# A change to a kernel

A Trainium2 kernel in Tile for eight cores. Each change is traced through the code before it is run; then its result is given, and at the end why.

## The inputs

From the reference program:

~~~python
D_MODEL = 2048
BATCH = 1
SEQ = 512
DEPTH = 1
GRID_W = 64
HEAD_DIM = 128
N_Q_HEADS = 8
N_KV_HEADS = 2
Q_PER_KV = N_Q_HEADS // N_KV_HEADS
ATTN_W = N_Q_HEADS * HEAD_DIM
KV_W = N_KV_HEADS * HEAD_DIM
ROPE_THETA = 10000.0
Q_BLOCK = 128
HYENA_W = D_MODEL - ATTN_W
HYENA_GROUPS = 8
HYENA_ORDER = 2
SHORT_TAPS = 3
FILTER_EMB = 33
FILTER_HIDDEN = 64
DECAY_TARGET = 1e-2
FAST_DECAY_PCT = 0.3
SLOW_DECAY_PCT = 1.5
IN_W = (HYENA_ORDER + 1) * HYENA_W + ATTN_W + 2 * KV_W + 2 * D_MODEL
D_FF = -(-8 * D_MODEL // (3 * 256)) * 256
EPS = 1e-6
kernel_name = "hybrid_hyena_gqa_gated_encoder"
_drawn_inputs = setup_float32
def setup_float32(seed: int = 0) -> dict:
    key = jax.random.key(0)
    ks = jax.random.split(key, 32)
    f32 = jnp.float32
    def dense(k, shape, fan_in):
        return jax.random.normal(k, (DEPTH,) + shape, f32) * (fan_in ** -0.5)
    def gain(k, n):
        return 1.0 + 0.05 * jax.random.normal(k, (DEPTH, n), f32)
    def small(k, shape):
        return 0.01 * jax.random.normal(k, (DEPTH,) + shape, f32)
    return {
        "x": jax.random.normal(ks[0], (BATCH, SEQ, D_MODEL), f32),
        "mix_norm_g": gain(ks[1], D_MODEL),
        "w_in": dense(ks[2], (D_MODEL, IN_W), D_MODEL),
        "b_gate": small(ks[3], (2 * D_MODEL,)),
        "hy_conv_w": dense(ks[4], (SHORT_TAPS, (HYENA_ORDER + 1) * HYENA_W), SHORT_TAPS),
        "hy_conv_b": small(ks[5], ((HYENA_ORDER + 1) * HYENA_W,)),
        "flt_w1": dense(ks[6], (FILTER_EMB, FILTER_HIDDEN), FILTER_EMB),
        "flt_b1": small(ks[7], (FILTER_HIDDEN,)),
        "flt_w2": dense(ks[8], (FILTER_HIDDEN, FILTER_HIDDEN), FILTER_HIDDEN),
        "flt_b2": small(ks[9], (FILTER_HIDDEN,)),
        "flt_w3": dense(ks[10], (FILTER_HIDDEN, FILTER_HIDDEN), FILTER_HIDDEN),
        "flt_b3": small(ks[11], (FILTER_HIDDEN,)),
        "flt_w4": dense(ks[12], (FILTER_HIDDEN, 2 * HYENA_W), FILTER_HIDDEN),
        "flt_freq": gain(ks[13], FILTER_HIDDEN),
        "hy_bias": jax.random.normal(ks[14], (DEPTH, HYENA_W), f32),
        "q_norm_g": gain(ks[15], HEAD_DIM),
        "k_norm_g": gain(ks[16], HEAD_DIM),
        "w_br_hyena": dense(ks[17], (HYENA_W, D_MODEL), HYENA_W),
        "w_br_attn": dense(ks[18], (ATTN_W, D_MODEL), ATTN_W),
        "w_out": dense(ks[19], (D_MODEL, D_MODEL), D_MODEL),
        "ffn_norm_g": gain(ks[20], D_MODEL),
        "w_ffn_gate": dense(ks[21], (D_MODEL, D_FF), D_MODEL),
        "w_ffn_up": dense(ks[22], (D_MODEL, D_FF), D_MODEL),
        "w_ffn_down": dense(ks[23], (D_FF, D_MODEL), D_FF),
    }
def setup_float32(seed=0):
    import zlib
    import numpy as np
    out = dict(_drawn_inputs(seed))
    spreads = {}
    factors = {'b_gate': 22.102,
     'hy_conv_b': 6.436,
     'flt_b1': 8.0,
     'flt_b2': 8.0,
     'flt_b3': 8.0,
     'flt_freq': 8.0,
     'q_norm_g': 8.0,
     'k_norm_g': 8.0}
    for name, (base, spread) in spreads.items():
        noise = np.random.default_rng([zlib.crc32(name.encode()), seed]).standard_normal(out[name].shape)
        drawn = base * np.exp(spread * noise) if base else spread * noise
        out[name] = __import__('jax').numpy.asarray(drawn.astype(out[name].dtype))
    for name, factor in factors.items():
        out[name] = (out[name] * factor).astype(out[name].dtype)
    return out
def setup_inputs():
    return {k: jnp.asarray(v).astype(jnp.bfloat16) for k, v in setup_float32(0).items()}
~~~

## The kernel

This version passes the check below. Parts that the changes do not touch are left out, as marked.

~~~python
import contextlib
import math
import numpy as np
import ml_dtypes
import concourse.bass as bass
from concourse import mybir
BF = mybir.dt.bfloat16
FH = mybir.dt.float16
F32 = mybir.dt.float32
ACT = mybir.ActivationFunctionType
OP = mybir.AluOpType
AX = mybir.AxisListType
ALL8 = ("core_a", "core_b", "hbm")
EPS = 1e-6
def input_shard_spec():
    return {
        "w_br_hyena": (None, None, ALL8),
        "w_br_attn": (None, None, ALL8),
        "w_out": (None, None, ALL8),
# ... lines 20 to 22 left out
        "ffn_norm_g": (None, ALL8),
        "hy_bias": (None, ALL8),
    }
def _tables():
    n = 512
    f = np.arange(n) + 0.5
    t = np.arange(n)
    w4 = 2 * np.pi * np.outer(t + 0.5, f) / 1024.0
    wk = 2 * np.pi * np.outer(t, f) / 1024.0
    def mat(a):
        return a.reshape(4, 128, n).transpose(1, 0, 2)
    dft = np.stack([mat(np.cos(w4)), mat(np.sin(w4)), mat(np.cos(wk)), mat(np.sin(wk))], axis=1)
    dft = np.ascontiguousarray(dft).astype(ml_dtypes.bfloat16)
    pos = np.arange(n, dtype=np.float64)
    tt = pos / (n - 1)
    fb = np.linspace(1e-4, 15, 16)
    ang = (2.0 * math.pi * pos / n)[:, None] * fb[None, :]
    z = np.concatenate([tt[:, None], np.cos(ang), -np.sin(ang)], axis=-1)
    zT = np.ascontiguousarray(z.T).astype(np.float32)
    maxd = math.log(1e-2) / 0.3
    mind = math.log(1e-2) / 1.5
    deltas = np.abs(np.linspace(mind, maxd, 1024))
    dec = np.exp(-tt[:, None] * deltas[None, :])
    decb = dec.copy()
    decb[0] = 0.0
    d2 = np.stack([dec, decb], axis=1)
    d2 = d2.reshape(4, 128, 2, 8, 128).transpose(3, 1, 0, 2, 4)
    d2 = np.ascontiguousarray(d2).astype(ml_dtypes.bfloat16)
    inv = 10000.0 ** (-np.arange(0, 64, 2) / 64.0)
    row = np.repeat(np.arange(8), 64)
    col = np.tile(np.arange(64), 8)
    ar = row[:, None] * inv[None]
    ac = col[:, None] * inv[None]
    C = np.concatenate([np.cos(ar), np.cos(ar), np.cos(ac), np.cos(ac)], -1)
    S = np.concatenate([-np.sin(ar), np.sin(ar), -np.sin(ac), np.sin(ac)], -1)
    rope = np.stack([C.reshape(4, 128, 128).transpose(1, 0, 2), S.reshape(4, 128, 128).transpose(1, 0, 2)], axis=1)
    tab = np.concatenate([np.eye(128), rope.reshape(128, -1)], axis=1)
    tab = np.ascontiguousarray(tab).astype(np.float16)
    return dft, zT, d2, tab
def kernel(tc, ins, outs):
    nc = tc.nc
    V, S, G, T = nc.vector, nc.scalar, nc.gpsimd, nc.tensor
    out = outs[0]
    pid = nc.partition_id()
    dft_np, zT_np, dec_np, tab_np = _tables()
# ... lines 68 to 73 stand in the diff
    GR = [list(range(8))]
    es = contextlib.ExitStack()
    with es:
        P = es.enter_context(tc.sbuf_pool(name="persist", bufs=1))
        psM = es.enter_context(tc.psum_pool(name="psM", bufs=4))
        psA = es.enter_context(tc.psum_pool(name="psA", bufs=4))
        xgE = [P.tile([128, 8, 2, 256], BF, name=f"xgE{h}") for h in range(2)]
        ssE = [P.tile([128, 8, 2], F32, name=f"ssE{h}") for h in range(2)]
        tab = P.tile([128, 1152], FH, name="tab")
        idh = tab[:, 0:128]
        rope = tab[:, 128:1152].rearrange("p (m t d) -> p m t d", m=2, t=4)
        idf = P.tile([128, 128], F32, name="idf")
        idb = P.tile([128, 128], BF, name="idb")
        ones_b = P.tile([128, 1], BF, name="ones_b")
        ones_f = P.tile([128, 128], F32, name="ones_f")
        xoT = P.tile([128, 2, 512], BF, name="xoT")
        bg = P.tile([128, 4], F32, name="bg")
        gf = P.tile([128, 2], F32, name="gf")
        cc = es.enter_context(contextlib.ExitStack())
        A = cc.enter_context(tc.sbuf_pool(name="phase1", bufs=1))
        hT = A.tile([128, 16, 512], FH, name="hT")
        wkv = A.tile([128, 16, 64], BF, name="wkv")
        sA = A.tile([128, 16, 256], BF, name="sA")
        sB = A.tile([128, 16, 256], BF, name="sB")
        wq = sB[:, :, 128:256]
        wh = [sB[:, :, 0:128], sA[:, :, 128:256], sA[:, :, 0:128]]
        wg = [A.tile([128, 16, 256], BF, name=f"wg{g}") for g in range(2)]
        dft = A.tile([128, 2, 4, 512], BF, name="dft")
        kvr = A.tile([128, 4, 64], FH, name="kvr")
        wbh = A.tile([128, 8, 256], BF, name="wbh")
        wba = A.tile([128, 8, 256], BF, name="wba")
        wo = A.tile([128, 16, 256], BF, name="wo")
        yhE = A.tile([128, 8, 512], BF, name="yhE")
        yaE = A.tile([128, 8, 512], BF, name="yaE")
        mE = [A.tile([128, 8, 2, 256], BF, name=f"mE{h}") for h in range(2)]
        thg = A.tile([128, 4, 512], BF, name="thg")
        yh = A.tile([128, 512], BF, name="yh")
# ... lines 111 to 118 stand in the diff
        colx = contextlib.ExitStack()
        col = colx.enter_context(
            tc.collective(
                replica_groups=GR,
                shared_outs=[h3E[:], kvE[:], yhE[:], yaE[:], mE[0][:], mE[1][:], xgE[0][:], xgE[1][:], ssE[0][:], ssE[1][:]],
                sems=11,
            )
        )
        def gather(c, dst, src, sem, pat="R p f -> S p R f", wait=True):
            inc = c.remote_dma_broadcast_einops(dst, src, remote_sem=sem, repeat=pat)
            if wait:
                c.wait_inc(sem, inc, acquire=[dst])
            return inc
# ... lines 132 to 214 stand in the diff
        cwb = A.tile([128, 3, 3], BF, name="cwb")
        cbb = A.tile([128, 3], BF, name="cbb")
# ... lines 217 to 317 stand in the diff
            V.tensor_tensor(t0[:], src[:], tab[:, 0], OP.mult)
            sv = src[:].rearrange("p t (a s d) -> p (t a) s d", a=2, s=2)
            tv = tab[:, 1].rearrange("p t (a s d) -> p (t a) s d", a=2, s=2)
            ov = t1[:].rearrange("p t (a s d) -> p (t a) s d", a=2, s=2)
            for s in range(2):
                V.tensor_tensor(ov[:, :, s], sv[:, :, 1 - s], tv[:, :, s], OP.mult)
            V.tensor_tensor(dst[:], t0[:], t1[:], OP.add)
        rq = W.tile([128, 4], F32, name="rq")
        V.tensor_scalar(rq[:], qsq[:], 1.0 / 128, EPS, OP.mult, OP.add)
        G.tensor_tensor(rq[:], rq[:], pw[:, 0:4], OP.pow)
        qr = W.tile([128, 4, 128], FH, name="qr")
        rope_apply(qs, rt[:, 0], qr, "q")
        V.tensor_scalar(rq[:], rq[:], 128.0**-0.5, None, OP.mult)
        g2 = V.snap((pid // 4) * 2) if hasattr(V, "snap") else (pid // 4) * 2
        ko = W.tile([128, 4, 128], FH, name="ko")
        vo = W.tile([128, 4, 128], FH, name="vo")
        V.tensor_copy(ko[:].rearrange("p t (r d) -> p r t d", r=2), kvE[:, bass.ds(g2, 2)])
        V.tensor_copy(vo[:].rearrange("p t (r d) -> p r t d", r=2), kvE[:, bass.ds(g2 + 4, 2)])
        ksq = W.tile([128, 4], F32, name="ksq")
        for t4 in range(4):
            S.activation(jq[:], ko[:, t4], ACT.Square, accum_out=ksq[:, t4 : t4 + 1])
        V.tensor_scalar(ksq[:], ksq[:], 1.0 / 128, EPS, OP.mult, OP.add)
        G.tensor_tensor(ksq[:], ksq[:], pw[:, 0:4], OP.pow)
        kn = ko
        for t4 in range(4):
            V.tensor_scalar(kn[:, t4], ko[:, t4], ksq[:, t4 : t4 + 1], None, OP.mult)
        kro = W.tile([128, 4, 128], FH, name="kro")
        rope_apply(kn, rt[:, 1], kro, "k")
        qT = W.tile([128, 512], FH, name="qT")
        kT = W.tile([128, 512], FH, name="kT")
        for src, dst, eng in ((qr, qT, S), (kro, kT, V)):
            pt = psA.tile([128, 4, 128], FH, name="ptq", tag="aux")
            for t4 in range(4):
                T.transpose(pt[:, t4], src[:, t4], idh)
            if eng is S:
# ... lines 353 to 408 stand in the diff
        for m in range(2):
            pU = psA.tile([128, 4, 128], F32, name="pU", tag="aux")
            for fc in range(4):
                for t4 in range(4):
                    T.matmul(pU[:, fc], dft[:, m, t4, fc * 128 : (fc + 1) * 128], zt[:, t4], start=t4 == 0, stop=t4 == 3)
            if m == 0:
                S.copy(U[:, m], pU[:])
            else:
                V.tensor_copy(U[:, m], pU[:])
        t0 = dkv[:, 4]
        t1 = dkv[:, 5]
        t2 = dkv[:, 6]
        t3 = dkv[:, 7]
        V.tensor_tensor(t0, U[:, 0], Kf[:, 0], OP.mult)
        V.tensor_tensor(t1, U[:, 1], Kf[:, 1], OP.mult)
        V.tensor_tensor(Yf[:, 0], t0, t1, OP.add)
        V.tensor_tensor(t2, U[:, 1], Kf[:, 0], OP.mult)
        V.tensor_tensor(t3, U[:, 0], Kf[:, 1], OP.mult)
        V.tensor_tensor(Yf[:, 1], t2, t3, OP.subtract)
        pC = psA.tile([128, 512], F32, name="pC", tag="aux")
        for m in range(2):
            for fc in range(4):
                T.matmul(pC[:], Yf[:, m, fc], dft[:, m, fc], start=(m == 0 and fc == 0), stop=(m == 1 and fc == 3))
        bz = W.tile([128, 512], F32, name="ac")
        V.tensor_scalar(bz[:], z[:], hb[:], None, OP.mult)
# ... lines 434 to 446 stand in the diff
            for c in range(2):
                pa = psM.tile([128, 256], F32, name="pa", tag="mm")
                for k in range(8):
                    T.matmul(pa[:], wba[:, k, c * 128 : (c + 1) * 128], yaE[:, k, ts_], start=k == 0, stop=k == 7)
# ... lines 451 to 459 stand in the diff
        R2 = [P.tile([128, 256], F32, name=f"R2{h}") for h in range(2)]
        for hf in range(2):
            ts_ = slice(hf * 256, hf * 256 + 256)
            xg = P.tile([128, 2, 256], BF, name=f"xg{hf}")
            sqs = []
            pss = psA.tile([128, 2], F32, name="pss", tag="aux")
            for c in range(2):
                po = psM.tile([128, 256], F32, name="po", tag="mm")
                for k in range(16):
                    T.matmul(po[:], wo[:, k, c * 128 : (c + 1) * 128], mE[hf][:, k // 2, k % 2], start=k == 0, stop=k == 15)
                x1 = P.tile([128, 256], F32, name=f"x1{c}")
                V.scalar_tensor_tensor(x1[:], po[:], 0.5, xoT[:, c, ts_], OP.mult, OP.add)
                S.activation(xg[:, c], x1[:], ACT.Copy, scale=gf[:, c : c + 1])
                sq = P.tile([128, 256], BF, name=f"sq{c}")
                S.activation(sq[:], x1[:], ACT.Square)
                sqs.append(sq)
                V.tensor_copy(x1h[:, c, ts_], x1[:])
                V.tensor_tensor(x1l[:, c, ts_], x1[:], x1h[:, c, ts_], OP.subtract)
            for b in range(2):
                for c in range(2):
                    T.matmul(
                        pss[:, b : b + 1], sqs[c][:, b * 128 : b * 128 + 128], ones_b[:], start=c == 0, stop=c == 1
# ... lines 482 to 484 left out
            i1 = gather(col, xgE[hf][:], xg[:], col.sems[5 + hf], "R p c f -> S p R c f", wait=False)
            i2 = gather(col, ssE[hf][:], sso[:], col.sems[5 + hf], "R p f -> S p R f", wait=False)
            col.wait_inc(col.sems[5 + hf], i1 + i2, acquire=[xgE[hf][:], ssE[hf][:]])
        colx.close()
        B = es.enter_context(tc.sbuf_pool(name="phase2", bufs=1, reuse_waits="tile"))
        wd = B.tile([128, 44, 256], BF, name="wd")
        gt = A.tile([128, 16, 512], BF, name="hT")
        gw = [A.tile([128, 16, 256], BF, name="sA"), A.tile([128, 16, 256], BF, name="wg0"), gt[:, :, 0:256]]
        uw = [A.tile([128, 16, 256], BF, name="sB"), A.tile([128, 16, 256], BF, name="wg1"), gt[:, :, 256:384]]
        hid = [
            [A.tile([128, 8, 2, 256], BF, name=n) for n in ("yhE", "yaE")],
            [A.tile([128, 8, 2, 256], BF, name=n) for n in ("mE0", "mE1")],
        ]
        hid[0].append(A.tile([128, 8, 1, 256], BF, name="wbh"))
        hid[1].append(A.tile([128, 8, 1, 256], BF, name="wba"))
        hmx = [B.tile([128, 9, 256], BF, name=f"hmx{h}") for h in range(2)]
        oE = [A.tile([128, 2, 8, 256], BF, name=n) for n in ("dft", "wo")]
        wgv = ins["w_ffn_gate"][0].rearrange("(k p) c -> p k c", p=128)
        wuv = ins["w_ffn_up"][0].rearrange("(k p) c -> p k c", p=128)
# ... lines 504 to 509 left out
        wdv = ins["w_ffn_down"][0].rearrange("(r q) c -> r q c", r=8)
        for r in range(8):
            nc.sync.dma_start(wd[:, r * 5 : r * 5 + 5], wdv[r, 0:640].rearrange("(c p) n -> p c n", p=128))
        for s in range(2):
            nc.sync.dma_start(
                wd[s * 64 : s * 64 + 64, 40:44],
                ins["w_ffn_down"][0].rearrange("(j s q) c -> s q j c", j=4, s=2)[s, 640:704],
            )
        c2 = es.enter_context(
            tc.collective(
                replica_groups=GR,
                shared_outs=[t[:] for t in hid[0] + hid[1] + hmx + oE],
                sems=11,
            )
        )
        def norm_scale(hf):
            rs = B.tile([128, 4], F32, name=f"rs{hf}")
# ... lines 527 to 533 stand in the diff
                T.matmul(pR[:, b], ones_f[:], dg[:, b], start=True, stop=True)
            V.tensor_copy(R2[hf][:], pR[:].rearrange("p b t -> p (b t)"))
        def proj(w, lo, hf):
            p = psM.tile([128, 256], F32, name="pf2", tag="mm")
            for k in range(16):
                T.matmul(p[:], w[:, k, lo : lo + 128], xgE[hf][:, k // 2, k % 2], start=k == 0, stop=k == 15)
            return p
        ho = [A.tile([128, 8, 256], BF, name=n) for n in ("kvE", "thg")]
        def pair(c, hf):
            p = proj(gw[c // 2], (c % 2) * 128, hf)
            t = B.tile([128, 256], F32, name=f"ft{c % 2}")
            V.tensor_tensor(t[:], p[:], R2[hf][:], OP.mult)
            s = B.tile([128, 256], F32, name=f"fs{c % 2}")
            S.activation(s[:], t[:], ACT.Silu)
            p = proj(uw[c // 2], (c % 2) * 128, hf)
            u = B.tile([128, 256], F32, name=f"fu{c % 2}")
            V.tensor_tensor(u[:], p[:], R2[hf][:], OP.mult)
# ... lines 551 to 565 stand in the diff
                if j == 0 and hf == 1:
                    norm_scale(1)
                sem = c2.sems[3 * hf + j]
                pair(2 * j, hf)
                if j < 2:
                    pair(2 * j + 1, hf)
                    gather(c2, hid[hf][j][:], ho[hf][:, 2 * j : 2 * j + 2], sem, "R p c f -> S p R c f")
                else:
                    mixed(hf)
                    i1 = gather(c2, hid[hf][2][:], ho[hf][:, 4:5], sem, "R p c f -> S p R c f", wait=False)
                    i2 = gather(c2, hmx[hf][0:64, 1:9], ho[hf][0:64, 5], sem, "R p f -> S p R f", wait=False)
                    i3 = gather(c2, hmx[hf][64:128, 0:8], ho[hf][64:128, 5], sem, "R p f -> S p R f", wait=False)
                    c2.wait_inc(sem, i1 + i2 + i3, acquire=[hid[hf][2][:], hmx[hf][:]])
        def down(hf, b, lo, n, oo):
            tl = slice(b * 128, b * 128 + 128)
            tg = slice(hf * 256 + b * 128, hf * 256 + b * 128 + 128)
            p = psM.tile([128, n], F32, name="pd", tag="mm")
            cs = slice(lo, lo + n)
            first = True
            for c in range(5):
                for r in range(8):
                    T.matmul(p[:], hid[hf][c // 2][:, r, c % 2, tl], wd[:, r * 5 + c, cs], start=first, stop=False)
                    first = False
            for j in range(4):
                T.matmul(p[:], hmx[hf][:, 2 * j + 1, tl], wd[:, 40 + j, cs], start=False, stop=False)
            for c in range(n // 128):
                for q, src in enumerate((x1h, x1l)):
                    T.matmul(
                        p[:, c * 128 : c * 128 + 128],
                        src[:, lo // 128 + c, tg],
                        idb[:],
# ... lines 597 to 600 left out
        for hf in range(2):
            for b in range(2):
                oo = B.tile([128, 256], BF, name=f"oo{b}")
                ns = 2 if hf == 1 and b == 1 else 1
                w = 256 // ns
                dst = oE[hf][:, b]
                for q in range(ns):
                    down(hf, b, q * w, w, oo)
                    gather(
                        c2,
                        dst[:, :, q * w : q * w + w],
                        oo[:, q * w : q * w + w],
                        c2.sems[6 + hf * 2 + b + q],
                        "R p c -> S p R c",
                    )
                t0 = hf * 256 + b * 128
                nc.sync.dma_start(out[0, t0 : t0 + 128, :].rearrange("p (r c) -> p r c", r=8), dst)
~~~

## The check

Each version is built for the chip and then run in the instruction-level simulator with its race detector on. The run must end, and the outputs must be finite and agree with the reference within bounds. A version can fail by a data race, a semaphore race, a deadlock, NaN or inf, wrong values, a read of memory that it has not written, or a refusal by the build. The simulator fills memory that was never written with NaN and refuses most reads of bytes that still belong to an earlier tile. Tile gives a tile its slot at its first write; tiles of one tag take their slots in the order in which the code first writes them, while other ready work may be reordered; a deadlock over slots is found when the kernel is built. The race detector takes semaphore waits and drains, with what follows from them, as order. Queue order serves between TensorE's matmuls and transposes, except in the row-tile case below; on another engine it does not order a compute instruction's write after an earlier compute instruction's read, whatever the distance. It also counts as data races, when nothing orders them, two engines on one PSUM bank and 32-partition quadrant, reads included; two matmuls from different row tiles of one tiling mode into one bank and quadrant; and two Pool instructions in which different Q7 cores both read or both write the same 16 partitions, the cores being counted from each operand's start partition. A wait on an engine's compute instruction covers its earlier compute instructions. Most reads of SBUF or PSUM bytes last written under another tensor's name are refused, padding included.

## Change 1, to the kernel above

~~~diff
--- before.py
+++ after.py
@@ -68,6 +68,7 @@
     dft_d = nc.inline_tensor(dft_np, name="dft_tab")
     zT_d = nc.inline_tensor(zT_np, name="z_tab")
     dec_d = nc.inline_tensor(dec_np, name="dec_tab")
+    id_b = nc.inline_tensor(np.eye(128).astype(ml_dtypes.bfloat16), name="id_b")
     tab_d = nc.inline_tensor(tab_np, name="half_tab")
     x = ins["x"][0]
     w_in = ins["w_in"][0]
@@ -111,8 +112,6 @@
         ya = A.tile([128, 512], BF, name="ya")
         qs = A.tile([128, 4, 128], FH, name="qs")
         qsq = A.tile([128, 4], F32, name="qsq")
-        m0 = A.tile([128, 256], F32, name="m0")
-        m1 = A.tile([128, 256], F32, name="m1")
         mo = [A.tile([128, 2, 256], BF, name=f"mo{h}") for h in range(2)]
         kvE = A.tile([128, 8, 4, 64], FH, name="kvE")
         h3E = A.tile([64, 8, 64], BF, name="h3E")
@@ -132,83 +131,19 @@
         St = tc.sbuf_pool(name="stage", bufs=1)
         St_ = St.__enter__()
         xs = [St_.tile([128, 2048], BF, name=f"xs{i}") for i in range(4)]
-        xn = [St_.tile([128, 2048], FH, name=f"xn{i}") for i in range(4)]
+        sqj = St_.tile([128, 2048], BF, name="sqj")
         def wcols(lo, n):
             return w_in[:, bass.ds(lo, n)].rearrange("(k p) c -> p k c", p=128)
+        ET = mybir.EngineType
+        early = tc.manual_schedule(engines={ET.SP, ET.Pool, ET.Activation, ET.DVE})
+        early.__enter__()
         pw = P.tile([128, 4], F32, name="pw")
         gx = A.tile([128, 16], BF, name="gx")
-        S.dma_start(gx[:], ins["mix_norm_g"][0].rearrange("(k p) -> p k", p=128))
-        S.dma_start(tab[:], tab_d[:, :])
         zT = A.tile([33, 64], F32, name="zT")
-        S.dma_start(zT[:], zT_d[:, bass.ds(pid * 64, 64)])
         w1b = A.tile([33, 64], BF, name="w1b")
         w23b = A.tile([64, 2, 64], BF, name="w23b")
         w4b = A.tile([64, 2, 128], BF, name="w4b")
         fv = A.tile([64, 4], BF, name="fv")
-        S.dma_start(w1b[:], ins["flt_w1"][0])
-        nc.sync.dma_start(xs[0][:], x[0:128, :])
-        nc.sync.dma_start(wkv[:], wcols(4096 + pid * 64, 64))
-        nc.sync.dma_start(xs[1][:], x[128:256, :])
-        nc.sync.dma_start(xs[2][:], x[256:384, :])
-        nc.sync.dma_start(xs[3][:], x[384:512, :])
-        nc.sync.dma_start(wq, wcols(3072 + pid * 128, 128))
-        for g in (2, 1):
-            nc.sync.dma_start(wh[g], wcols(g * 1024 + pid * 128, 128))
-        nc.sync.dma_start(dft[:], dft_d[:, 0:2])
-        nc.sync.dma_start(wh[0], wcols(pid * 128, 128))
-        for j, nm in enumerate(["flt_b1", "flt_b2", "flt_b3", "flt_freq"]):
-            G.dma_start(fv[:, j : j + 1], ins[nm][0].rearrange("(p o) -> p o", o=1))
-        G.dma_start(w23b[:, 0], ins["flt_w2"][0])
-        G.dma_start(w23b[:, 1], ins["flt_w3"][0])
-        G.memset(pw[:], -0.5)
-        def late_loads():
-            G.dma_start(w4b[:], ins["flt_w4"][0].rearrange("k (j c) -> k j c", j=2)[:, :, bass.ds(pid * 128, 128)])
-            G.dma_start(gqk[:, 0], ins["q_norm_g"][0:1, :].to_broadcast([128, 128]))
-            G.dma_start(gqk[:, 1], ins["k_norm_g"][0:1, :].to_broadcast([128, 128]))
-            for g in range(3):
-                G.dma_start(cwb[:, g], ins["hy_conv_w"][0][:, bass.ds(g * 1024 + pid * 128, 128)].rearrange("j c -> c j"))
-                G.dma_start(cbb[:, g : g + 1], ins["hy_conv_b"][0:1, bass.ds(g * 1024 + pid * 128, 128)].rearrange("o c -> c o"))
-            G.dma_start(hbb[:], ins["hy_bias"].rearrange("o c -> c o"))
-            for g in range(2):
-                G.dma_start(
-                    bgb[:, 2 * g : 2 * g + 2],
-                    ins["b_gate"][0:1, bass.ds(g * 2048 + pid * 256, 256)].rearrange("o (c p) -> p (o c)", p=128),
-                )
-            G.dma_start(gfb[:], ins["ffn_norm_g"].rearrange("o (c p) -> p (o c)", p=128))
-            G.tensor_copy(cw[:], cwb[:])
-            G.tensor_copy(cb[:], cbb[:])
-            G.tensor_copy(hb[:], hbb[:])
-            G.tensor_copy(gf[:], gfb[:])
-            G.tensor_scalar(bg[:], bgb[:], 0.5, None, OP.mult)
-            for i in range(2):
-                gv = gqk[:, i].rearrange("p (a s d) -> p a s d", a=2, s=2)
-                pv = gsw[:, i].rearrange("p (a s d) -> p a s d", a=2, s=2)
-                for q in range(2):
-                    V.tensor_copy(pv[:, :, q], gv[:, :, 1 - q])
-                V.tensor_tensor(rt[:, i, 0], rope[:, 0], gqk[:, i].unsqueeze(1).to_broadcast([128, 4, 128]), OP.mult)
-                V.tensor_tensor(rt[:, i, 1], rope[:, 1], gsw[:, i].unsqueeze(1).to_broadcast([128, 4, 128]), OP.mult)
-        def filter_mlp():
-            w1 = A.tile([33, 64], F32, name="w1")
-            w23 = A.tile([64, 2, 64], F32, name="w23")
-            fvf = A.tile([64, 4], F32, name="fvf")
-            fsc = A.tile([64, 1], F32, name="fsc")
-            V.tensor_copy(w1[:], w1b[:])
-            V.tensor_copy(w23[:], w23b[:])
-            V.tensor_copy(fvf[:], fv[:])
-            V.tensor_scalar(fsc[:], fvf[:, 3:4], 1.0 / (2.0 * math.pi), None, OP.mult)
-            h = zT
-            MAG = 12582912.0
-            for l in range(3):
-                pf = psA.tile([64, 64], F32, name="pf", tag="aux")
-                T.matmul(pf[:], w1[:] if l == 0 else w23[:, l - 1], h[:], start=True, stop=True)
-                v = A.tile([64, 64], F32, name=f"fv{l}")
-                n = A.tile([64, 64], F32, name=f"fn{l}")
-                V.tensor_scalar(v[:], pf[:], fvf[:, l : l + 1], fsc[:], OP.add, OP.mult)
-                V.tensor_scalar(n[:], v[:], MAG, -MAG, OP.add, OP.add)
-                V.tensor_tensor(v[:], v[:], n[:], OP.subtract)
-                h = A.tile([64, 64], BF if l == 2 else F32, name=f"fh{l}")
-                S.activation(h[:], v[:], ACT.Sin, scale=6.283185)
-            gather(col, h3E[:], h[:], col.sems[7])
         gqk = A.tile([128, 2, 128], BF, name="gqk")
         gsw = A.tile([128, 2, 128], BF, name="gsw")
         rt = A.tile([128, 2, 2, 4, 128], FH, name="rt")
@@ -217,101 +152,158 @@
         hbb = A.tile([128, 1], BF, name="hbb")
         bgb = A.tile([128, 4], BF, name="bgb")
         gfb = A.tile([128, 2], BF, name="gfb")
+        for i in range(4):
+            nc.sync.dma_start(xs[i][:], x[i * 128 : i * 128 + 128, :])
+        nc.sync.dma_start(wq, wcols(3072 + pid * 128, 128))
+        for g in (2, 1):
+            nc.sync.dma_start(wh[g], wcols(g * 1024 + pid * 128, 128))
+        nc.sync.dma_start(wkv[:], wcols(4096 + pid * 64, 64))
+        nc.sync.dma_start(dft[:], dft_d[:, 0:2])
+        nc.sync.dma_start(wh[0], wcols(pid * 128, 128))
+        S.dma_start(idb[:], id_b[:, :])
+        S.dma_start(gx[:], ins["mix_norm_g"][0].rearrange("(k p) -> p k", p=128))
+        S.dma_start(zT[:], zT_d[:, bass.ds(pid * 64, 64)])
+        S.dma_start(w1b[:], ins["flt_w1"][0])
+        for j, nm in enumerate(["flt_b1", "flt_b2", "flt_b3", "flt_freq"]):
+            G.dma_start(fv[:, j : j + 1], ins[nm][0].rearrange("(p o) -> p o", o=1))
+        G.dma_start(w23b[:, 0], ins["flt_w2"][0])
+        G.dma_start(w23b[:, 1], ins["flt_w3"][0])
+        G.memset(pw[:], -0.5)
+        G.memset(ones_b[:], 1.0)
+        G.memset(ones_f[:], 1.0)
+        for g in range(3):
+            G.dma_start(cwb[:, g], ins["hy_conv_w"][0][:, bass.ds(g * 1024 + pid * 128, 128)].rearrange("j c -> c j"))
+        G.dma_start(
+            cbb[:], ins["hy_conv_b"][0].rearrange("(g c) -> g c", g=3)[:, bass.ds(pid * 128, 128)].rearrange("g c -> c g")
+        )
         cw = A.tile([128, 3, 3], F32, name="cw")
         cb = A.tile([128, 3], F32, name="cb")
         hb = A.tile([128, 1], F32, name="hb")
         gxf = A.tile([128, 16], F32, name="gxf")
+        w1 = A.tile([33, 64], F32, name="w1")
+        w23 = A.tile([64, 2, 64], F32, name="w23")
+        fvf = A.tile([64, 4], F32, name="fvf")
+        fsc = A.tile([64, 1], F32, name="fsc")
+        st = A.tile([128, 4], F32, name="st")
+        r1 = A.tile([128, 4], F32, name="r1")
+        jq = A.tile([128, 128], BF, name="jq")
+        Rb = A.tile([128, 512], F32, name="Rb")
         V.tensor_copy(gxf[:], gx[:])
-        st = A.tile([128, 4, 4], F32, name="st")
-        jq = A.tile([128, 128], BF, name="jq")
+        MAG = 12582912.0
+        mlp_h = [zT]
+        def mlp(l):
+            pf = psA.tile([64, 64], F32, name="pf", tag="aux")
+            T.matmul(pf[:], w1[:] if l == 0 else w23[:, l - 1], mlp_h[0][:], start=True, stop=True)
+            v = A.tile([64, 64], F32, name=f"fv{l}")
+            n = A.tile([64, 64], F32, name=f"fn{l}")
+            V.tensor_scalar(v[:], pf[:], fvf[:, l : l + 1], fsc[:], OP.add, OP.mult)
+            V.tensor_scalar(n[:], v[:], MAG, -MAG, OP.add, OP.add)
+            V.tensor_tensor(v[:], v[:], n[:], OP.subtract)
+            h = A.tile([64, 64], BF if l == 2 else F32, name=f"fh{l}")
+            S.activation(h[:], v[:], ACT.Sin, scale=6.283185)
+            mlp_h[0] = h
         for tt in range(4):
+            S.activation(sqj[:], xs[tt][:], ACT.Square, accum_out=st[:, tt : tt + 1])
+            if tt > 0:
+                mlp(tt - 1)
+            for kg in range(2):
+                pt = psA.tile([128, 8, 128], BF, name="pt", tag="aux")
+                for k in range(8):
+                    T.transpose(pt[:, k], xs[tt][:, (kg * 8 + k) * 128 : (kg * 8 + k + 1) * 128], idb[:])
+                dst = hT[:, kg * 8 : kg * 8 + 8, tt * 128 : (tt + 1) * 128]
+                V.tensor_tensor(dst, pt[:], gxf[:, kg * 8 : kg * 8 + 8].unsqueeze(2).to_broadcast([128, 8, 128]), OP.mult)
             if tt == 0:
-                S.activation(xn[tt][:, 0:1024], xs[tt][:, 0:1024], ACT.Square, accum_out=st[:, tt, 0:1])
-                V.scalar_tensor_tensor(
-                    xn[tt][:, 1024:2048], xs[tt][:, 1024:2048], 1.0, xs[tt][:, 1024:2048], OP.mult, OP.mult, accum_out=st[:, tt, 1:2]
-                )
-                V.tensor_tensor(st[:, tt, 2:3], st[:, tt, 0:1], st[:, tt, 1:2], OP.add)
-            else:
-                S.activation(xn[tt][:], xs[tt][:], ACT.Square, accum_out=st[:, tt, 2:3])
-            V.tensor_scalar(st[:, tt, 2:3], st[:, tt, 2:3], 1.0 / 2048, EPS, OP.mult, OP.add)
-            G.tensor_tensor(st[:, tt, 3:4], st[:, tt, 2:3], pw[:, 0:1], OP.pow)
-            V.tensor_scalar(xn[tt][:], xs[tt][:], st[:, tt, 3:4], None, OP.mult)
-            for kg in range(4):
-                pt = psA.tile([128, 4, 128], FH, name="pt", tag="aux")
-                for k in range(4):
-                    T.transpose(pt[:, k], xn[tt][:, (kg * 4 + k) * 128 : (kg * 4 + k + 1) * 128], idh)
-                dst = hT[:, kg * 4 : kg * 4 + 4, tt * 128 : (tt + 1) * 128]
-                if kg < 3:
-                    V.tensor_tensor(
-                        dst, pt[:], gxf[:, kg * 4 : kg * 4 + 4].unsqueeze(2).to_broadcast([128, 4, 128]), OP.mult
-                    )
-                else:
-                    for k in range(4):
-                        S.activation(dst[:, k], pt[:, k], ACT.Copy, scale=gxf[:, kg * 4 + k : kg * 4 + k + 1])
-            pkv = psM.tile([128, 64], F32, name="pkv", tag="mm")
-            for k in range(16):
-                T.matmul(pkv[:], hT[:, k, tt * 128 : (tt + 1) * 128], wkv[:, k], start=k == 0, stop=k == 15)
-            S.copy(kvr[:, tt], pkv[:])
+                V.tensor_copy(w1[:], w1b[:])
+                V.tensor_copy(w23[:], w23b[:])
+                V.tensor_copy(fvf[:], fv[:])
+                V.tensor_scalar(fsc[:], fvf[:, 3:4], 1.0 / (2.0 * math.pi), None, OP.mult)
+                V.tensor_copy(idf[:], idb[:])
+                V.tensor_copy(idh, idb[:])
+        V.tensor_scalar(st[:], st[:], 1.0 / 2048, EPS, OP.mult, OP.add)
+        G.tensor_tensor(r1[:], st[:], pw[:], OP.pow)
+        gather(col, h3E[:], mlp_h[0][:], col.sems[7])
+        G.dma_start(hbb[:], ins["hy_bias"].rearrange("o c -> c o"))
+        G.dma_start(w4b[:], ins["flt_w4"][0].rearrange("k (j c) -> k j c", j=2)[:, :, bass.ds(pid * 128, 128)])
+        G.dma_start(gqk[:, 0], ins["q_norm_g"][0:1, :].to_broadcast([128, 128]))
+        G.dma_start(gqk[:, 1], ins["k_norm_g"][0:1, :].to_broadcast([128, 128]))
+        G.tensor_copy(cw[:], cwb[:])
+        G.tensor_copy(cb[:], cbb[:])
+        for g in range(2):
+            G.dma_start(
+                bgb[:, 2 * g : 2 * g + 2],
+                ins["b_gate"][0:1, bass.ds(g * 2048 + pid * 256, 256)].rearrange("o (c p) -> p (o c)", p=128),
+            )
+        G.dma_start(gfb[:], ins["ffn_norm_g"].rearrange("o (c p) -> p (o c)", p=128))
+        S.dma_start(tab[:], tab_d[:, :])
+        dg4 = A.tile([128, 4, 128], F32, name="m01")
+        pRb = psA.tile([128, 4, 128], F32, name="pRb", tag="aux")
+        for tt in range(4):
+            V.tensor_scalar(dg4[:, tt], idf[:], r1[:, tt : tt + 1], None, OP.mult)
+            T.matmul(pRb[:, tt], ones_f[:], dg4[:, tt], start=True, stop=True)
+        S.copy(Rb[:], pRb[:].rearrange("p a b -> p (a b)"))
+        for tt in range(4):
             pq = psM.tile([128, 128], F32, name="pq", tag="mm")
             for k in range(16):
                 T.matmul(pq[:], hT[:, k, tt * 128 : (tt + 1) * 128], wq[:, k], start=k == 0, stop=k == 15)
-            V.tensor_copy(qs[:, tt], pq[:])
-            S.activation(jq[:], pq[:], ACT.Square, accum_out=qsq[:, tt : tt + 1])
-            if tt == 0:
-                V.tensor_copy(idb[:], idh)
-                V.tensor_copy(idf[:], idh)
-                G.memset(ones_b[:], 1.0)
-                G.memset(ones_f[:], 1.0)
-            if tt == 1:
-                filter_mlp()
-        gather(col, kvE[:], kvr[:], col.sems[0], "R p t d -> S p R t d")
-        late_loads()
+            V.tensor_scalar(qs[:, tt], pq[:], r1[:, tt : tt + 1], None, OP.mult)
+            S.activation(jq[:], pq[:], ACT.Square, scale=r1[:, tt : tt + 1], accum_out=qsq[:, tt : tt + 1])
+        early.__exit__(None, None, None)
         St.__exit__(None, None, None)
         Wp = tc.sbuf_pool(name="work", bufs=1, reuse_waits="tile")
         W = Wp.__enter__()
         dec = W.tile([128, 4, 2, 128], BF, name="dec")
         dk = W.tile([128, 2, 4, 512], BF, name="dk")
         xo = W.tile([128, 8, 256], BF, name="pr")[:, 0:4]
-        nc.sync.dma_start(dk[:], dft_d[:, 2:4])
-        nc.sync.dma_start(dec[:], dec_d[bass.ds(pid, 1)].rearrange("o p a b c -> (o p) a b c"))
-        for g in range(2):
-            nc.sync.dma_start(wg[g][:], wcols(4608 + g * 2048 + pid * 256, 256))
-        nc.sync.dma_start(xo, x[:, bass.ds(pid * 256, 256)].rearrange("(t p) c -> p t c", p=128))
-        nc.sync.dma_start(wbh[:], ins["w_br_hyena"][0].rearrange("(k p) c -> p k c", p=128))
-        nc.sync.dma_start(wba[:], ins["w_br_attn"][0].rearrange("(k p) c -> p k c", p=128))
-        nc.sync.dma_start(wo[:], ins["w_out"][0].rearrange("(k p) c -> p k c", p=128))
-        for c in range(2):
-            px = psA.tile([128, 4, 128], BF, name="px", tag="aux")
-            for t4 in range(4):
-                T.transpose(px[:, t4], xo[:, t4, c * 128 : (c + 1) * 128], idb[:])
-            V.tensor_copy(xoT[:, c], px[:].rearrange("p a b -> p (a b)"))
-        h3 = h3E[:].rearrange("p r t -> p (r t)")
-        kr = W.tile([128, 4, 2, 128], BF, name="f0")
-        ka = W.tile([128, 4, 2, 128], BF, name="f1")
+        with tc.manual_schedule(engines={ET.SP}):
+            nc.sync.dma_start(dec[:], dec_d[bass.ds(pid, 1)].rearrange("o p a b c -> (o p) a b c"))
+            nc.sync.dma_start(dk[:], dft_d[:, 2:4])
+            for g in range(2):
+                nc.sync.dma_start(wg[g][:], wcols(4608 + g * 2048 + pid * 256, 256))
+            nc.sync.dma_start(xo, x[:, bass.ds(pid * 256, 256)].rearrange("(t p) c -> p t c", p=128))
+            nc.sync.dma_start(wba[:], ins["w_br_attn"][0].rearrange("(k p) c -> p k c", p=128))
+            nc.sync.dma_start(wbh[:], ins["w_br_hyena"][0].rearrange("(k p) c -> p k c", p=128))
+            nc.sync.dma_start(wo[:], ins["w_out"][0].rearrange("(k p) c -> p k c", p=128))
+        uc = {}
+        def hyena_proj(g):
+            ph = psM.tile([128, 512], F32, name="ph", tag="mm")
+            for k in range(16):
+                T.matmul(ph[:], wh[g][:, k], hT[:, k], start=k == 0, stop=k == 15)
+            up = W.tile([128, 514], FH, name="up")
+            G.memset(up[:, 0:1], 0.0)
+            G.memset(up[:, 513:514], 0.0)
+            V.tensor_tensor(up[:, 1:513], ph[:], Rb[:], OP.mult)
+            ac = W.tile([128, 512], F32, name="ac")
+            S.activation(ac[:], up[:, 1:513], ACT.Identity, bias=cb[:, g : g + 1], scale=cw[:, g, 1:2])
+            V.scalar_tensor_tensor(ac[:], up[:, 0:512], cw[:, g, 0:1], ac[:], OP.mult, OP.add)
+            u = W.tile([128, 512], BF, name=f"u{g}")
+            V.scalar_tensor_tensor(u[:], up[:, 2:514], cw[:, g, 2:3], ac[:], OP.mult, OP.add)
+            uc[g] = u
+        hyena_proj(2)
+        hyena_proj(1)
+        for tt in range(4):
+            pkv = psM.tile([128, 64], F32, name="pkv", tag="mm")
+            for k in range(16):
+                T.matmul(pkv[:], hT[:, k, tt * 128 : (tt + 1) * 128], wkv[:, k], start=k == 0, stop=k == 15)
+            S.activation(kvr[:, tt], pkv[:], ACT.Copy, scale=r1[:, tt : tt + 1])
+        gather(col, kvE[:], kvr[:], col.sems[0], "R p t d -> S p R t d")
+        z = W.tile([128, 512], BF, name="z")
+        V.tensor_tensor(z[:], uc[2][:], uc[1][:], OP.mult)
+        zt = W.tile([128, 4, 128], BF, name="zt")
+        pz = psA.tile([128, 4, 128], BF, name="pz", tag="aux")
         for t4 in range(4):
-            pk = psA.tile([128, 256], F32, name="pk", tag="aux")
-            T.matmul(pk[:], h3[:, t4 * 128 : (t4 + 1) * 128], w4b[:].rearrange("p a b -> p (a b)"), start=True, stop=True)
-            V.tensor_tensor(kr[:, t4].rearrange("p a b -> p (a b)"), pk[:], dec[:, t4].rearrange("p a b -> p (a b)"), OP.mult)
-        S.activation(ka[:], kr[:], ACT.Abs)
-        ed = W.tile([128, 2, 4, 128], BF, name="f2")
-        V.tensor_tensor(ed[:, 0], kr[:, :, 0], kr[:, :, 1], OP.add)
-        V.tensor_tensor(ed[:, 1], kr[:, :, 1], kr[:, :, 0], OP.subtract)
-        pn = psA.tile([128, 1], F32, name="pn", tag="aux")
-        for t4 in range(4):
-            for a in range(2):
-                T.matmul(pn[:], ka[:, t4, a], ones_b[:], start=(t4 == 0 and a == 0), stop=(t4 == 3 and a == 1))
-        invn = W.tile([128, 1], F32, name="invn")
-        V.tensor_scalar(invn[:], pn[:], 512.0, None, OP.mult)
-        V.reciprocal(invn[:], invn[:])
-        Kf = W.tile([128, 2, 4, 128], BF, name="Kf")
-        for m in range(2):
-            pK = psA.tile([128, 4, 128], F32, name="pK", tag="aux")
-            for fc in range(4):
-                for t4 in range(4):
-                    T.matmul(
-                        pK[:, fc], dk[:, m, t4, fc * 128 : (fc + 1) * 128], ed[:, m, t4], start=t4 == 0, stop=t4 == 3
-                    )
-            S.copy(Kf[:, m], pK[:])
+            T.transpose(pz[:, t4], z[:, t4 * 128 : (t4 + 1) * 128], idb[:])
+        S.copy(zt[:], pz[:])
+        for i in range(2):
+            gv = gqk[:, i].rearrange("p (a s d) -> p a s d", a=2, s=2)
+            pv = gsw[:, i].rearrange("p (a s d) -> p a s d", a=2, s=2)
+            for q in range(2):
+                V.tensor_copy(pv[:, :, q], gv[:, :, 1 - q])
+            V.tensor_tensor(rt[:, i, 0], rope[:, 0], gqk[:, i].unsqueeze(1).to_broadcast([128, 4, 128]), OP.mult)
+            V.tensor_tensor(rt[:, i, 1], rope[:, 1], gsw[:, i].unsqueeze(1).to_broadcast([128, 4, 128]), OP.mult)
+        G.tensor_copy(hb[:], hbb[:])
+        G.tensor_copy(gf[:], gfb[:])
+        G.tensor_scalar(bg[:], bgb[:], 0.5, None, OP.mult)
+        hyena_proj(0)
         def rope_apply(src, tab, dst, nm):
             t0 = W.tile([128, 4, 128], FH, name="rp0")
             t1 = W.tile([128, 4, 128], FH, name="rp1")
@@ -353,56 +345,33 @@
                 S.copy(dst[:], pt[:].rearrange("p a b -> p (a b)"))
             else:
                 V.tensor_copy(dst[:], pt[:].rearrange("p a b -> p (a b)"))
-        mx = W.tile([128, 4], F32, name="mx")
-        sm = W.tile([128, 4], F32, name="sm")
-        ri = W.tile([128, 4], F32, name="ri")
-        pr = W.tile([128, 4, 512], FH, name="pr")
-        pnm = pr
+        h3 = h3E[:].rearrange("p r t -> p (r t)")
+        kr = W.tile([128, 4, 2, 128], BF, name="f0")
+        ka = W.tile([128, 8, 2, 128], BF, name="pT")[:, 0:4]
         for t4 in range(4):
-            pS = psA.tile([128, 512], F32, name="pS", tag="aux")
-            T.matmul(pS[:], qT[:, t4 * 128 : (t4 + 1) * 128], kT[:], start=True, stop=True)
-            c1 = slice(t4, t4 + 1)
-            V.tensor_reduce(mx[:, c1], pS[:], AX.X, OP.max, negate=True)
-            V.tensor_tensor(mx[:, c1], mx[:, c1], rq[:, c1], OP.mult)
-            S.activation(pr[:, t4], pS[:], ACT.Exp, bias=mx[:, c1], scale=rq[:, c1], accum_out=sm[:, c1])
-            V.reciprocal(ri[:, c1], sm[:, c1])
-            V.tensor_scalar(pnm[:, t4], pr[:, t4], ri[:, c1], None, OP.mult)
-        pT = W.tile([128, 4, 512], FH, name="pT")
-        for kc in range(4):
-            pp = psA.tile([128, 512], FH, name="pp", tag="aux")
-            for t4 in range(4):
-                T.transpose(pp[:, t4 * 128 : (t4 + 1) * 128], pnm[:, t4, kc * 128 : (kc + 1) * 128], idh)
-            if kc % 2 == 0:
-                S.copy(pT[:, kc], pp[:])
-            else:
-                V.tensor_copy(pT[:, kc], pp[:])
-        pY = psA.tile([128, 512], F32, name="pY", tag="aux")
-        for kc in range(4):
-            T.matmul(pY[:], vo[:, kc], pT[:, kc], start=kc == 0, stop=kc == 3)
-        S.copy(ya[:], pY[:])
-        gather(col, yaE[:], ya[:], col.sems[1])
-        uc = {}
-        for g in (2, 1, 0):
-            ph = psM.tile([128, 512], F32, name="ph", tag="mm")
-            for k in range(16):
-                T.matmul(ph[:], wh[g][:, k], hT[:, k], start=k == 0, stop=k == 15)
-            up = W.tile([128, 514], FH, name="up")
-            G.memset(up[:, 0:1], 0.0)
-            G.memset(up[:, 513:514], 0.0)
-            ac = W.tile([128, 512], F32, name="ac")
-            S.activation(ac[:], ph[:], ACT.Identity, bias=cb[:, g : g + 1], scale=cw[:, g, 1:2])
-            S.copy(up[:, 1:513], ph[:])
-            V.scalar_tensor_tensor(ac[:], up[:, 0:512], cw[:, g, 0:1], ac[:], OP.mult, OP.add)
-            u = W.tile([128, 512], BF, name=f"u{g}")
-            V.scalar_tensor_tensor(u[:], up[:, 2:514], cw[:, g, 2:3], ac[:], OP.mult, OP.add)
-            uc[g] = u
-        z = W.tile([128, 512], BF, name="z")
-        V.tensor_tensor(z[:], uc[2][:], uc[1][:], OP.mult)
-        zt = W.tile([128, 4, 128], BF, name="zt")
-        pz = psA.tile([128, 4, 128], BF, name="pz", tag="aux")
+            pk = psA.tile([128, 256], F32, name="pk", tag="aux")
+            T.matmul(pk[:], h3[:, t4 * 128 : (t4 + 1) * 128], w4b[:].rearrange("p a b -> p (a b)"), start=True, stop=True)
+            V.tensor_tensor(kr[:, t4].rearrange("p a b -> p (a b)"), pk[:], dec[:, t4].rearrange("p a b -> p (a b)"), OP.mult)
+        S.activation(ka, kr[:], ACT.Abs)
+        ed = W.tile([128, 2, 4, 128], BF, name="f2")
+        V.tensor_tensor(ed[:, 0], kr[:, :, 0], kr[:, :, 1], OP.add)
+        V.tensor_tensor(ed[:, 1], kr[:, :, 1], kr[:, :, 0], OP.subtract)
+        pn = psA.tile([128, 1], F32, name="pn", tag="aux")
         for t4 in range(4):
-            T.transpose(pz[:, t4], z[:, t4 * 128 : (t4 + 1) * 128], idb[:])
-        S.copy(zt[:], pz[:])
+            for a in range(2):
+                T.matmul(pn[:], ka[:, t4, a], ones_b[:], start=(t4 == 0 and a == 0), stop=(t4 == 3 and a == 1))
+        invn = W.tile([128, 1], F32, name="invn")
+        V.tensor_scalar(invn[:], pn[:], 512.0, None, OP.mult)
+        V.reciprocal(invn[:], invn[:])
+        Kf = W.tile([128, 2, 4, 128], BF, name="Kf")
+        for m in range(2):
+            pK = psA.tile([128, 4, 128], F32, name="pK", tag="aux")
+            for fc in range(4):
+                for t4 in range(4):
+                    T.matmul(
+                        pK[:, fc], dk[:, m, t4, fc * 128 : (fc + 1) * 128], ed[:, m, t4], start=t4 == 0, stop=t4 == 3
+                    )
+            S.copy(Kf[:, m], pK[:])
         dkv = W.tile([128, 8, 4, 128], BF, name="dk")
         U = dkv[:, 0:2]
         Yf = dkv[:, 2:4]
@@ -434,13 +403,48 @@
         V.scalar_tensor_tensor(bz[:], pC[:], invn[:], bz[:], OP.mult, OP.add)
         V.tensor_tensor(yh[:], bz[:], uc[0][:], OP.mult)
         gather(col, yhE[:], yh[:], col.sems[2])
+        for c in range(2):
+            px = psA.tile([128, 4, 128], BF, name="px", tag="aux")
+            for t4 in range(4):
+                T.transpose(px[:, t4], xo[:, t4, c * 128 : (c + 1) * 128], idb[:])
+            V.tensor_copy(xoT[:, c], px[:].rearrange("p a b -> p (a b)"))
+        mx = W.tile([128, 4], F32, name="mx")
+        sm = W.tile([128, 4], F32, name="sm")
+        ri = W.tile([128, 4], F32, name="ri")
+        pr = W.tile([128, 4, 512], FH, name="pr")
+        pnm = pr
+        for t4 in range(4):
+            pS = psA.tile([128, 512], F32, name="pS", tag="aux")
+            T.matmul(pS[:], qT[:, t4 * 128 : (t4 + 1) * 128], kT[:], start=True, stop=True)
+            c1 = slice(t4, t4 + 1)
+            V.tensor_reduce(mx[:, c1], pS[:], AX.X, OP.max, negate=True)
+            V.tensor_tensor(mx[:, c1], mx[:, c1], rq[:, c1], OP.mult)
+            S.activation(pr[:, t4], pS[:], ACT.Exp, bias=mx[:, c1], scale=rq[:, c1], accum_out=sm[:, c1])
+            V.reciprocal(ri[:, c1], sm[:, c1])
+            V.tensor_scalar(pnm[:, t4], pr[:, t4], ri[:, c1], None, OP.mult)
+        pT = W.tile([128, 4, 512], FH, name="pT")
+        for kc in range(4):
+            pp = psA.tile([128, 512], FH, name="pp", tag="aux")
+            for t4 in range(4):
+                T.transpose(pp[:, t4 * 128 : (t4 + 1) * 128], pnm[:, t4, kc * 128 : (kc + 1) * 128], idh)
+            if kc % 2 == 0:
+                S.copy(pT[:, kc], pp[:])
+            else:
+                V.tensor_copy(pT[:, kc], pp[:])
+        pY = psA.tile([128, 512], F32, name="pY", tag="aux")
+        for kc in range(4):
+            T.matmul(pY[:], vo[:, kc], pT[:, kc], start=kc == 0, stop=kc == 3)
+        S.copy(ya[:], pY[:])
+        gather(col, yaE[:], ya[:], col.sems[1])
         for g in range(2):
             for c in range(2):
                 pg = psM.tile([128, 512], F32, name="pg", tag="mm")
                 for k in range(16):
                     T.matmul(pg[:], wg[g][:, k, c * 128 : (c + 1) * 128], hT[:, k], start=k == 0, stop=k == 15)
                 j = 2 * g + c
-                S.activation(thg[:, j], pg[:], ACT.Tanh, bias=bg[:, j : j + 1], scale=0.5)
+                tg = W.tile([128, 512], F32, name="ac" if c == 0 else "f0")
+                V.tensor_tensor(tg[:], pg[:], Rb[:], OP.mult)
+                S.activation(thg[:, j], tg[:], ACT.Tanh, bias=bg[:, j : j + 1], scale=0.5)
         Wp.__exit__(None, None, None)
         for hf in range(2):
             ts_ = slice(hf * 256, hf * 256 + 256)
@@ -451,9 +455,11 @@
                 pb = psM.tile([128, 256], F32, name="pb", tag="mm")
                 for k in range(8):
                     T.matmul(pb[:], wbh[:, k, c * 128 : (c + 1) * 128], yhE[:, k, ts_], start=k == 0, stop=k == 7)
-                V.scalar_tensor_tensor(m0[:], thg[:, 2 + c, ts_], 1.0, pa[:], OP.add, OP.mult)
-                V.scalar_tensor_tensor(m1[:], thg[:, c, ts_], 1.0, pb[:], OP.add, OP.mult)
-                V.tensor_tensor(mo[hf][:, c], m0[:], m1[:], OP.add)
+                m01 = A.tile([128, 2, 256], F32, name="m01")
+                m0, m1 = m01[:, 0], m01[:, 1]
+                V.scalar_tensor_tensor(m0, thg[:, 2 + c, ts_], 1.0, pa[:], OP.add, OP.mult)
+                V.scalar_tensor_tensor(m1, thg[:, c, ts_], 1.0, pb[:], OP.add, OP.mult)
+                V.tensor_tensor(mo[hf][:, c], m0, m1, OP.add)
             gather(col, mE[hf][:], mo[hf][:], col.sems[3 + hf], "R p c f -> S p R c f")
         x1h = P.tile([128, 2, 512], BF, name="x1h")
         x1l = P.tile([128, 2, 512], BF, name="x1l")
@@ -527,7 +533,7 @@
             V.tensor_reduce(rs[:, 0:2], ssE[hf][:].rearrange("p r t -> p t r"), AX.X, OP.add)
             V.tensor_scalar(rs[:, 0:2], rs[:, 0:2], 1.0 / 2048, EPS, OP.mult, OP.add)
             G.tensor_tensor(rs[:, 2:4], rs[:, 0:2], pw[:, 0:2], OP.pow)
-            dg = B.tile([128, 2, 128], F32, name="dg")
+            dg = A.tile([128, 4, 128], F32, name="m01")
             pR = psA.tile([128, 2, 128], F32, name="pR", tag="aux")
             for b in range(2):
                 V.tensor_scalar(dg[:, b], idf[:], rs[:, 2 + b : 3 + b], None, OP.mult)
@@ -551,15 +557,16 @@
             V.tensor_tensor(ho[hf][:, c], u[:], s[:], OP.mult)
         def mixed(hf):
             p = proj(gw[2], 128, hf)
-            t = B.tile([64, 256], F32, name="ftm")
-            V.tensor_tensor(t[:], p[0:64], R2[hf][0:64], OP.mult)
-            s = B.tile([128, 256], F32, name="fsm")
-            S.activation(s[0:64], t[:], ACT.Silu)
-            S.activation(s[64:128], t[:], ACT.Silu)
-            u = B.tile([128, 256], F32, name="fum")
+            mx4 = A.tile([128, 4, 256], F32, name="rt")
+            t = mx4[0:64, 0]
+            V.tensor_tensor(t, p[0:64], R2[hf][0:64], OP.mult)
+            s = mx4[:, 1]
+            S.activation(s[0:64], t, ACT.Silu)
+            S.activation(s[64:128], t, ACT.Silu)
+            u = mx4[:, 2]
             V.tensor_tensor(u[64:128], p[64:128], R2[hf][64:128], OP.mult)
             V.tensor_tensor(u[0:64], p[64:128], R2[hf][64:128], OP.mult)
-            V.tensor_tensor(ho[hf][:, 5], u[:], s[:], OP.mult)
+            V.tensor_tensor(ho[hf][:, 5], u, s, OP.mult)
         norm_scale(0)
         for j in range(3):
             for hf in range(2):
~~~

### Trace

1. Hunks in order.
   - `id_b`: new inline bf16 identity.
   - `m0`, `m1` leave A.
   - Stage: `xn` is replaced by one `sqj`. A `manual_schedule` region over SP, Pool, Activation and DVE is opened, and loads are reordered inside it.
   - Normalisation leaves `hT`. `r1` [128,4] and `Rb` [128,512] now carry 1/rms, and `mlp(l)` is split over the token loop.
   - Tag `m01` serves `dg4`, `m01` and `dg`.
   - In W, `ka` moves to tag `pT`, and `tg` uses tags `ac` and `f0`. The hyena projections for g=2 and g=1 come first, then kv, the hyena projection for g=0, filter, convolution, and attention last of these.
   - `mixed` moves its three temporaries into tag `rt`.

2. Are names defined before use in the early region? `gqk`, `cwb`, `hbb`, `bgb` and `gfb` are A tiles created above the moved DMAs. `cw`, `w1`, `fvf`, `st`, `r1` and `Rb` are created before the token loop. `idb` is written by `S.dma_start(idb[:], id_b[:, :])` before the first transpose reads it. `tab_d` remains and loads `tab` later. Every first read has an earlier writer under the same tile.

3. Token loop by hand.
   - tt=0: Square of xs[0] goes to `sqj`, with its sum in `st[:,0:1]`. For kg=0 and 1, eight transposes each fill `pt` [128,8,128] bf16, which is 8·128·2 = 2048 B, exactly one bank. Input, identity and output are all bf16. Then `w1`, `w23`, `fvf`, `fsc`, `idf` and `idh` are written.
   - tt=1: `mlp(0)` reads `w1` and `zT`. tt=2: `mlp(1)` reads `w23[:, 0]`. tt=3: `mlp(2)` reads `w23[:, 1]` and makes a bf16 `h`.
   - Three layers run, as before, and the gather then sends `mlp_h[0]`, [64,64], to `h3E` [64,8,64].

4. Could fixed program order on four engines close a cycle?
   - The DVE order at tt=1 is the mlp(0) operations, then the two `pt` reads. The mlp operations wait for `pf`, whose matmul needs `w1`, written by DVE at tt=0.
   - The Activation order is Square(tt), then Sin. Sin needs earlier DVE operations only.
   - Tag `aux` with four banks runs pt, pt, pf0, pt, pt, pf1 and so on, consumed by DVE in that same order. The fifth tile needs the first one released, which is an earlier DVE instruction.
   - Pool's `pow` needs `st`, from earlier operations. `dg4` needs `idf` and `r1`. All edges point backward in the text, so no cycle appears.
   - The h3E wait needs each core's own send, which precedes it. Cores are symmetric, so on each of them the send precedes the wait, and no cycle between them appears.

5. `idh` is a view of `tab`. DVE writes `tab[:, 0:128]`, and later `S.dma_start(tab[:], tab_d[:, :])` overwrites the same bytes. Is the pair unordered? Both accesses are under one tile, and Tile tracks write-after-write and emits the wait. The values agree anyway (`np.eye(128)` in the first 128 columns). The rope part is read only after that DMA.

6. Is the moved scale algebraically right?
   - `hT` holds x·g in fp16; 1/rms belongs to the token.
   - `pq`, `pkv` have tokens on partitions, so `r1[:, tt : tt + 1]` is a correct per-partition scale. Square with that scale gives (r·q)², matching `qs`.
   - For `ph` and `pg`, tokens lie on the free axis. `pRb[:,tt]` is ones_fᵀ·diag(r1[:,tt]), so out[m,n] = r1[n,tt]. The flattened `Rb` column is tt·128+n, the token index.
   - `up` gets ph·Rb before taps and bias, and `ac` reads `up[:, 1:513]`, so the bias `cb` stays unscaled. Gate: tanh(0.5·pg·Rb + bg) with bg already halved.
   - Nothing uses raw `hT` without a scale.

7. PSUM for `pRb`: four matmuls with start=True write disjoint 512 B column ranges of one 2 KiB bank. The Trainium skill states that the first-matmul flag clears bits over the bank but not data. None of the four accumulates later, so all four values survive. The single S.copy reads after all four.

8. Space.
   - Stage falls from 32 KiB to 16+4 = 20 KiB.
   - A loses m0 and m1 (2048 B) and gains m01 (2048) and Rb (2048), with small changes.
   - W loses the `f1` tag (2048).
   - B loses dg (1024) and ftm, fsm, fum (3072), more than A gains.
   - Growth per phase is nil or negative to within small padding.

9. Tag sizes and orders.
   - `pT`: ka is 8·2·128·2 = 4096 B, pT is 4·512·2 = 4096. `ka` is read by the `pn` matmuls, written before pT. Only `[:, 0:4]` is read and written.
   - `pr`: xo is read by the `px` transposes, now placed before the first write of `pr`.
   - `f0`: kr 2048 B, tg 2048 B, after kr's readers.
   - `ac`: ac for g=2, 1, 0, then bz, then tg for g=0 and g=1. bz is last read by `yh`, ahead of the first tg.
   - `dk`: dkv is first written by U after the pK matmuls.
   - No tile waits for one that a later write must release.

10. `up`: Pool memsets columns 0 and 513, and DVE fills 1:513. For g=1 the first memset waits for g=2's `up` readers, the last of them the `u2` operation. That operation needs only `ac` and `cw`. The fp16 start at byte 2 is element aligned. PSUM `ph` plus SBUF `Rb` gives one PSUM input, which is legal.

11. Does the gather order break a semaphore? h3E uses sems[7], kvE sems[0], yhE sems[2], yaE sems[1], mE 3 and 4, xg 5 and 6. Each is distinct, except the xg/ss pair, which is summed as before. Swapping hyena and attention gives no shared wait.

12. Phase 2.
    - `dg` under `m01` is 2048 B; only `[:, 0:2]` is written and read.
    - `mx4` under `rt` is 4·256·4 = 4096 B, the size of rt (2·2·4·128·2). Slice 0 is written on partitions 0–63 and only those are read. Slice 1 is written on both halves by the Silu pair, slice 2 on both halves by DVE, before the full product. Slice 3 is never read.
    - The last product has both SBUF inputs starting at partition 0, the same quadrant. The hf=1 tile follows the hf=0 reads by tag release.

13. DMA shapes: `cbb` [128,3] comes from (g c) with g=3, c=1024, sliced at pid·128 and turned to c,g. The indices equal the old g·1024+pid·128. The second manual block has only SP loads. `dec`, `dk` and `xo` wait for stage release, which depends on nothing loaded there.

14. Numerics: centre-tap input is now rounded to fp16 while the outer taps already were. `hT` keeps bf16-derived values of a few units in fp16. `jq` and `sqj` are scratch, and the sums are fp32. No overflow and no sizeable loss appears.

15. Weighing: no certain or possible fault was found. The riskiest new access is the reuse of `m01` and `rt` across phases, closed by Tile's per-tag release and by every read falling on bytes just written. What stays open is how the manual regions treat the collective's wait; the Trainium skill does not say, and the program order itself has no cycle. The forecast is a pass.

Verdict before the run: it passes the check (chance of passing: 80 in 100).

### Result

The version passed the check.

## Why change 1 passed

A near version deadlocked:

~~~text
concourse.bass_interp.DeadlockException: Deadlock detected!
Tile pr_799 (needed by I-804, InstActivation from kernel.py::419) is waiting for a slot of tag 'pr' (without tag= or offset=, a tile's tag is its name) of pool 'work' (bufs=1); all of that tag's slots are held by pr_440.
If the tiles on a line above must be live at the same time, raise bufs= for their tag or give some of them another tag.
Core 0, ins I-805, InstReciprocal from kernel.py::420 deadlocked waiting for instruction I-804, InstActivation from kernel.py::419 to complete in instruction I-805
[cut]
~~~

From that version to this one:

~~~diff
--- before.py
+++ after.py
@@ -172,8 +172,6 @@
         G.memset(ones_b[:], 1.0)
         G.memset(ones_f[:], 1.0)
-        G.dma_start(
-            cwb[:],
-            ins["hy_conv_w"][0].rearrange("j (g c) -> j g c", g=3)[:, :, bass.ds(pid * 128, 128)].rearrange("j g c -> c g j"),
-        )
+        for g in range(3):
+            G.dma_start(cwb[:, g], ins["hy_conv_w"][0][:, bass.ds(g * 1024 + pid * 128, 128)].rearrange("j c -> c j"))
         G.dma_start(
             cbb[:], ins["hy_conv_b"][0].rearrange("(g c) -> g c", g=3)[:, bass.ds(pid * 128, 128)].rearrange("g c -> c g")
@@ -406,4 +404,9 @@
         V.tensor_tensor(yh[:], bz[:], uc[0][:], OP.mult)
         gather(col, yhE[:], yh[:], col.sems[2])
+        for c in range(2):
+            px = psA.tile([128, 4, 128], BF, name="px", tag="aux")
+            for t4 in range(4):
+                T.transpose(px[:, t4], xo[:, t4, c * 128 : (c + 1) * 128], idb[:])
+            V.tensor_copy(xoT[:, c], px[:].rearrange("p a b -> p (a b)"))
         mx = W.tile([128, 4], F32, name="mx")
         sm = W.tile([128, 4], F32, name="sm")
@@ -434,9 +437,4 @@
         S.copy(ya[:], pY[:])
         gather(col, yaE[:], ya[:], col.sems[1])
-        for c in range(2):
-            px = psA.tile([128, 4, 128], BF, name="px", tag="aux")
-            for t4 in range(4):
-                T.transpose(px[:, t4], xo[:, t4, c * 128 : (c + 1) * 128], idb[:])
-            V.tensor_copy(xoT[:, c], px[:].rearrange("p a b -> p (a b)"))
         for g in range(2):
             for c in range(2):
~~~

The most fragile place is tag `pr` of pool `work` (bufs=1). `xo = W.tile([128, 8, 256], BF, name="pr")[:, 0:4]` and the attention tile `pr` share one slot, so the Exp write needs every reader of `xo` finished. Those readers are the `px` transposes, and `T.transpose(px[:, t4], xo[:, t4, ...` now stands after `gather(col, yhE...)` and before the softmax.

The near version put that block after `gather(col, yaE...)`. Its message says pr_799, needed by Activation I-804, waits for the slot held by pr_440, which from the code is `xo`'s tile.

The cycle is read from the code; the message prints only its first links. `px` has tag `aux`, and tiles of one tag are first written in code order. So `px` had to follow `pp`. `pp` reads `pnm`, which is `pr`, and `pr` could not be written until `px` had read `xo`. Moving the block earlier breaks the loop.

The deciding rule is the check's: a slot is taken at the first write, in code order within a tag. The kernel before the change was protected likewise, with `px` right after the loads. Tile found the near deadlock while building, so nothing reached a chip.

The trace in hindsight. The forecast was right. Step 9 decided it: "xo is read by the `px` transposes, now placed before the first write of `pr`" is the line whose move deadlocks the near version. It did not follow the `aux` order that makes the late placement a cycle. Step 10 has one false clause: "That operation needs only `ac` and `cw`"; it also reads `up[:, 2:514]`. The sizes in steps 3, 7, 8, 9 and 12 recount correctly. Step 15 ranked `m01` and `rt` riskiest; the near run points to `pr`. The pass settles step 15's doubt in the simulator: the first region builds and runs with the h3E gather, whose `wait_inc` only declares a count and holds no engine there; the `pk` matmuls that read `h3E`, after the region, are what wait. The second region holds only loads. No step rested on left-out lines.

To carry over. When a change moves the readers of a tile that shares a one-slot tag with a later tile, check that every reader comes before the later tile's first write, and that the readers' own tags (here PSUM `aux`) do not queue them behind consumers of that later tile.
